# A change to a kernel

A Trainium2 kernel in raw Bass. Each change is traced through the code before it is run; then its result is given, and at the end why.

## The inputs

From the reference program:

~~~python
D_MODEL = 1024
BATCH = 1
SEQ = 256
DEPTH = 1
NSA_HEADS = 8
NSA_KV_HEADS = 2
NSA_HEAD_DIM = 64
CMP_BLOCK = 32
CMP_STRIDE = 16
CMP_HIDDEN = 256
SEL_BLOCK = 64
SEL_TOPK = 8
WINDOW = 512
Q_BLOCK = 64
FORCE_BONUS = 1e4
GLA_HEADS = 4
GLA_KEY_DIM = 64
GLA_VAL_DIM = 128
GLA_CHUNK = 64
GLA_GATE_RANK = 16
GLA_TAU = 16.0
ROPE_THETA = 500000.0
ROPE_DIM = NSA_HEAD_DIM // 4
N_EXPERTS = 32
TOP_K = 4
D_FF = 1024
SWIGLU_LIMIT = 7.0
SWIGLU_ALPHA = 1.702
EXPERT_BLOCK = 256
EPS = 1e-6
NEG_INF = -1e30
NSA_WIDTH = NSA_HEADS * NSA_HEAD_DIM
NSA_KV_WIDTH = NSA_KV_HEADS * NSA_HEAD_DIM
GLA_KEY_WIDTH = GLA_HEADS * GLA_KEY_DIM
GLA_WIDTH = GLA_HEADS * GLA_VAL_DIM
IN_SIZES = (NSA_WIDTH, NSA_KV_WIDTH, NSA_KV_WIDTH, NSA_KV_WIDTH, NSA_KV_WIDTH, NSA_KV_WIDTH, NSA_KV_WIDTH,
            NSA_HEADS * 3, GLA_KEY_WIDTH, GLA_KEY_WIDTH, GLA_WIDTH, GLA_GATE_RANK, GLA_WIDTH)
IN_WIDTH = sum(IN_SIZES)
kernel_name = 'hybrid_nsa_gla_moe_block'
~~~

The reference program's inputs, by name, type and shape:

~~~text
x: float32 [1, 256, 1024]
positions: int32 [1, 256]
norm1_g: float32 [1, 1024]
w_in: float32 [1, 1024, 2856]
nsa_q_norm_g: float32 [1, 64]
nsa_k_norm_g: float32 [1, 3, 64]
cmp_pos_k: float32 [1, 32, 64]
cmp_w1_k: float32 [1, 2048, 256]
cmp_w2_k: float32 [1, 256, 64]
cmp_pos_v: float32 [1, 32, 64]
cmp_w1_v: float32 [1, 2048, 256]
cmp_w2_v: float32 [1, 256, 64]
gla_w_gate: float32 [1, 16, 256]
gla_b_gate: float32 [1, 256]
gla_norm_g: float32 [1, 128]
w_out: float32 [1, 1024, 1024]
norm2_g: float32 [1, 1024]
w_router: float32 [1, 1024, 32]
b_router: float32 [1, 32]
w_gate_up: float32 [1, 32, 1024, 2048]
b_gate_up: float32 [1, 32, 2048]
w_down: float32 [1, 32, 1024, 1024]
b_down: float32 [1, 32, 1024]
~~~

## The kernel

This version passes the check below. Parts that the changes do not touch are left out, as marked.

~~~python
import math
import numpy as np
import concourse.bass as bass
from concourse import mybir
from contextlib import ExitStack
F32 = mybir.dt.float32
I32 = mybir.dt.int32
ALU = mybir.AluOpType
ACT = mybir.ActivationFunctionType
AX = mybir.AxisListType
P = 128
S, D = 256, 1024
NT = S // P
DK = D // P
DH = 64
HKV, G = 2, 4
HQ = HKV * G
NCMP, CST, CBL = 15, 16, 32
HID = 256
HKO = 32
NCW = HKO + NCMP
GH, DV, CH = 4, 128, 64
RANK = 16
GTAU = 16.0
E, TOPK, FF = 32, 4, 1024
# ... lines 26 to 32 left out
PROJ = [("w", 1024, 280), ("kv", 512, 512), ("q", 0, 512), ("gqk", 1304, 512), ("gv", 1816, 512), ("gr", 2344, 512)]
# ... lines 34 to 42 left out
GROUPS = [-(-(E * (r + 1) - FIRST - LAST) // NSTEP) for r in range(ROUNDS)]
# ... lines 44 to 47 left out
UP_PIECES = 2
UP_K, DN_K = DK // UP_PIECES, DK
ROWW = 2 * FF
PARTS = {5: ("part0", 3), 6: ("part1", 1), 7: ("stage6", 3), 8: ("part3", 1), 9: ("down0", 2), 10: ("part0", 6), 11: ("part1", 2),
         12: ("part2", 1)}
ALL_PARTS = (6, 2, 1, 1)
FQ = DN_K // 2
# ... lines 55 to 63 stand in the diff
PI32 = 3.1415925
RSQRT_SEED = 1597463007.0
def heads_of(u):
# ... lines 67 to 69 left out
def decoder_layer(nc, x, positions, norm1_g, w_in, nsa_q_norm_g, nsa_k_norm_g, cmp_pos_k, cmp_w1_k, cmp_w2_k,
                  cmp_pos_v, cmp_w1_v, cmp_w2_v, gla_w_gate, gla_b_gate, gla_norm_g, w_out, norm2_g,
                  w_router, b_router, w_gate_up, b_gate_up, w_down, b_down, out):
    ctx = ExitStack()
    with ctx:
        place = [(nc.sbuf_base + 31) // 32 * 32]
        def at(name, shape, dt, offset):
            return nc.alloc_sbuf_tensor_at(name, shape, dt, offset=offset)
        def sb(name, shape, dt=F32):
            words = int(np.prod(shape[1:]))
            t = at(name, shape, dt, place[0])
            place[0] += (words * 4 + 31) // 32 * 32
            return t
        stage_at = place[0]
        stage = [sb(f"stage{i}", [P, SLOTW]) for i in range(NSLOT)]
        ident = sb("ident", [P, P])
        ones = sb("ones", [P, P])
# ... lines 87 to 90 left out
        bias_t = sb("bias_t", [P, 2 * FF // P, E])
# ... lines 92 to 98 left out
        extra = sb("extra", [P, SLOTW])
        spare = [place[0] + 4 * SLOTW * i for i in range(NRING - NSLOT - 1)]
        stage += [at(f"stage{NSLOT + i}", [P, SLOTW], F32, o) for i, o in enumerate(spare)]
# ... lines 102 to 108 stand in the diff
        hidt = sb("hidt", [P, 2, CH + NCW])
        qrt = sb("qrt", [P, G, S])
        assert place[0] <= spare[1]
# ... lines 112 to 114 left out
        sta = sb("sta", [P, 2, 3, DV])
        assert place[0] <= spare[2]
        place[0] = spare[2]
        pb_at = place[0]
# ... lines 119 to 128 left out
        gv = sb("gv", [P, NT, 512])
        gr = sb("gr", [P, NT, 512])
        stage.append(at(f"stage{NRING - 1}", [P, SLOTW], F32, a_at))
# ... lines 132 to 134 left out
        pairs = [at(f"pair{q}", [P, 2 * SLOTW], F32, slot_at[a]) for q, (a, b) in enumerate(PAIRS)]
        wrt = sb("wrt", [P, DK, E])
        brt = sb("brt", [P, E])
# ... lines 138 to 151 left out
        pgw = sb("pgw", [P, NT, 2, CAP])
        pgt = sb("pgt", [P, S])
        assert place[0] <= nc.sbuf_usable_end
# ... lines 155 to 161 stand in the diff
        glag = sb("glag", [P, DV])
        wgate = sb("wgate", [RANK + 1, 256])
        glrt = sb("glrt", [RANK + 1, S])
        w2 = sb("w2", [P, 2, 2, DH])
        cmask = sb("cmask", [P, 256])
# ... lines 167 to 173 stand in the diff
        kcq = sb("kcq", [NCW, DH])
        vcs = sb("vcs", [NCW, DH])
        poss = sb("poss", [P, NT], I32)
# ... lines 177 to 179 left out
        posl = sb("posl", [16, 2, P])
        post = sb("post", [P, 2, 16])
        kct = sb("kct", [P, NCMP])
# ... lines 183 to 189 stand in the diff
        pcs = at("pcs", [P, NT, G, DH], F32, pb_at)
        sgr = at("sgr", [P, NT, 512], F32, shared)
        ot = at("ot", [P, DK, S], F32, a_at)
        gsq = at("gsq", [P, 2, 512], F32, shared + 4096)
        x1t = at("x1t", [P, DK, S], F32, b_at)
# ... lines 195 to 201 stand in the diff
        def stc(*shape):
            n = int(np.prod(shape))
            v = st[:, st_used[0]:st_used[0] + n]
# ... lines 205 to 210 left out
        ms_x, rs_x, nw_x, rq_x = stc(NT), stc(NT), stc(NT), stc(NT)
# ... lines 212 to 219 left out
        lg, lgm = stc(NT, E + TOPK), stc(NT, E + TOPK)
        top, msk, gate, lgr = stc(NT, 8), stc(NT, E), stc(NT, E), stc(NT, E)
        gsum, ntop = stc(NT), stc(NT)
        s = {n: ctx.enter_context(nc.semaphore("s_" + n)) for n in (
            "xin0 xin1 w_low grows1 grows g1_full g1t xt_full xt ms_x rsx proj_full proj small const act dve rope sin "
            "late rows_full gains glrw glrt_full glrt bias decay_full absz loga bexp dec qd qdt_full qdt at_full ats "
            "u_full sta sgr grg o_full gsq glaout kx_full kx post_full post tb h_full sigh hid ht_full hidt "
# ... lines 227 to 260 left out
        def bc(ap, n):
            return ap.unsqueeze(len(ap.shape)).to_broadcast(list(ap.shape) + [n])
# ... lines 263 to 280 left out
        def _(sp):
# ... lines 282 to 284 left out
            for i in range(NF):
                if i >= NSLOT:
                    front_used(sp, i - NSLOT)
                if i < NP:
                    name, c0, width = PROJ[i]
# ... lines 290 to 410 left out
        def _(pool):
            c = [0]
            def step(ins):
                c[0] += 1
                ins.then_inc(s["const"], 1)
                pool.wait_ge(s["const"], c[0])
            def select(t, compare_op, fill, base, pattern, mult):
                step(nc.gpsimd.affine_select(out=t, in_=t, compare_op=compare_op, fill=fill, base=base,
                                             pattern=pattern, channel_multiplier=mult))
            step(nc.gpsimd.memset(ident[:], 0.0))
            select(ident[:], ALU.not_equal, 1.0, 0, [[-1, P]], 1)
            pool.dma_start(grows2[:], norm2_g[0].rearrange("(j q) -> j q", j=UP_PIECES)).then_inc(s["grows"], 16)
            step(nc.gpsimd.memset(glrt[:], 1.0))
            step(nc.gpsimd.memset(ones[:], 1.0))
            small = [
# ... lines 426 to 439 stand in the diff
                (wrt[:].rearrange("p (j i) e -> p j (i e)", i=UP_K), w_router[0].rearrange("(j p i) e -> p j (i e)", p=P, i=UP_K)),
            ] + [(bdn[r * E:(r + 1) * E, :], b_down[0][:, 512 * (r % 2):512 * (r % 2) + 512]) for r in range(4)]
            assert len(small) == N_SMALL and len(late) == N_LATE
            pool.wait_ge(s["stage0"], 16)
            pool.wait_ge(s["ms_x"], 2)
            for dst, src in small:
                pool.dma_start(dst, src, allow_slow_non_contiguous=True).then_inc(s["small"], 16)
            for dst, src in late:
                pool.dma_start(dst, src, allow_slow_non_contiguous=True).then_inc(s["late"], 16)
# ... lines 449 to 457 stand in the diff
            step(nc.gpsimd.memset(cmask[:], 0.0))
            select(cmask[:], ALU.is_ge, NEG, P, [[-1, 2 * P]], 1)
            step(nc.gpsimd.memset(mc01[:], 1.0))
            select(mc01[:], ALU.is_ge, 0.0, 1 - CBL, [[P, NT], [-CST, NCMP]], 1)
            step(nc.gpsimd.memset(stri[:], 1.0))
            select(stri[:], ALU.is_gt, 0.0, 0, [[1, P]], -1)
            step(nc.gpsimd.iota(iota_i[:], [[1, CAP]], base=1, channel_multiplier=0))
            assert c[0] == N_CONST, c[0]
        @block.scalar
        def _(act):
# ... lines 468 to 472 left out
            def evac(n):
                name, ti = PROJ[n // NT][0], n % NT
                b = banks[PROJ_BANKS[n]]
                def scaled(dst, src):
                    return nc.scalar.activation(dst, src, ACT.Copy, scale=rs_x[:, ti:ti + 1])
# ... lines 478 to 489 left out
                else:
                    last = scaled({"gv": gv, "gr": gr}[name][:, ti, :], b[:, 0:512])
                last.then_inc(s["proj"], 1)
            def exps(u):
# ... lines 494 to 496 left out
                for h in range(HKV):
                    for n in range(heads_of(u) // HKV):
                        v = pb[:, u % 2, h, n * keys:(n + 1) * keys]
                        c = h * (heads_of(u) // HKV) + n
                        nc.scalar.activation(v, v, ACT.Exp, bias=smax[:, u, c:c + 1], scale=SCALE,
                                             accum_out=sden[:, u, c:c + 1]).then_inc(s["pexp"], 1)
            def evac_pt(u):
                if u:
                    act.wait_ge(s["pv_full"], u)
                for h in range(HKV):
                    act.wait_ge(s["pt_full"], HKV * u + h + 1)
                    nc.scalar.copy(pt[:, h, :], banks[2 + h][:]).then_inc(s["pts"], 1)
# ... lines 509 to 516 left out
            evac(0)
            evac(1)
            evac(2)
            act.wait_ge(s["const"], 3)
# ... lines 521 to 528 stand in the diff
            act.wait_ge(s["absz"], 1)
            link(nc.scalar.activation(en[:], en[:], ACT.Exp, scale=-1.0))
            nc.scalar.activation(en[:], en[:], ACT.Ln, bias=1.0).then_inc(s["absz"], 1)
            act.wait_ge(s["rope"], 1)
            nc.scalar.activation(rope[:, 2, :, :], rope[:, 0, :, :], ACT.Sin)
            nc.scalar.activation(rope[:, 3, :, :], rope[:, 0, :, :], ACT.Sin, scale=0.5).then_inc(s["sin"], 1)
# ... lines 535 to 537 left out
            for i in range(2):
                for h in range(HKV):
                    nc.scalar.copy(kx[i * DH:(i + 1) * DH, :, h, :], kvt[h * DH:(h + 1) * DH, :, :, i])\
                        .then_inc(s["kx"], 1)
            act.wait_ge(s["post_full"], 1)
            nc.scalar.copy(post[:], banks[0][:, 256:288].rearrange("p (c k) -> p c k", c=2)).then_inc(s["post"], 1)
            evac(5)
            act.wait_ge(s["decay_full"], 2)
# ... lines 546 to 554 stand in the diff
            nc.scalar.activation(gsig, gt[:, :, 0:24], ACT.Tanh, scale=0.5).then_inc(s["gsg"], 1)
            for ti in range(NT):
                act.wait_ge(s["qt_full"], ti + 1)
                nc.scalar.copy(qt[:, :, ti * P:(ti + 1) * P], banks[4 + ti][:].rearrange("p (g t) -> p g t", g=G))\
                    .then_inc(s["qt"], 1)
            act.wait_ge(s["h_full"], 2)
            for r in (0, CH):
                nc.scalar.activation(hid[r:r + NCW, :], banks[3][r:r + NCW, 0:HID], ACT.Tanh, scale=0.5)\
                    .then_inc(s["sigh"], 1)
            for ti in range(NT):
                act.wait_ge(s["qr_full"], ti + 1)
                nc.scalar.copy(qrt[:, :, ti * P:(ti + 1) * P], banks[1 + ti][:].rearrange("p (g t) -> p g t", g=G))\
                    .then_inc(s["qrt"], 1)
            act.wait_ge(s["qr_full"], 3)
            nc.scalar.copy(kst[:], banks[4][:].rearrange("p (b t) -> p b t", b=2)).then_inc(s["qrt"], 1)
            exps(0)
            act.wait_ge(s["ht_full"], 1)
            nc.scalar.copy(hidt[:], banks[5][:, 0:2 * (CH + NCW)].rearrange("p (k n) -> p k n", k=2)).then_inc(s["hidt"], 1)
# ... lines 573 to 577 left out
            nc.scalar.copy(kct[0:DH, :], banks[5][0:DH, 384:384 + NCMP])
            nc.scalar.copy(kct[DH:P, :], banks[5][0:DH, 384 + HKO:384 + NCW]).then_inc(s["kct"], 1)
            evac(8)
            for n, t in enumerate((qdt, kdt)):
                act.wait_ge(s["qdt_full"], n + 1)
                nc.scalar.copy(t[:], banks[2 + n][:].rearrange("p (h t) -> p h t", h=2)).then_inc(s["qdt"], 1)
# ... lines 584 to 594 left out
            nc.scalar.activation(sgr[:], gr[:], ACT.Tanh, scale=0.5).then_inc(s["sgr"], 1)
            act.wait_ge(s["csub"], 1)
            for h in range(HKV):
                v = pcs[:, :, :, h * HKO:h * HKO + NCMP]
                nc.scalar.activation(v, v, ACT.Exp, scale=SCALE).then_inc(s["cexp"], 1)
            evac_pt(5)
            act.wait_ge(s["pv_full"], 6)
            for ti in range(NT):
                act.wait_ge(s["pct_full"], ti + 1)
                nc.scalar.copy(pt[0:DH, ti, :], banks[2 + ti][0:DH, :]).then_inc(s["pct"], 1)
# ... lines 605 to 622 left out
            def root(ti):
                act.wait_ge(s["sd"], 2 * ti + 1)
                nc.scalar.activation(sd_y[:, ti:ti + 1], ms2[:, ti, 1:2], ACT.Sqrt, scale=1.0 / D,
                                     bias=half_y[:, ti:ti + 1]).then_inc(s["sd"], 1)
# ... lines 627 to 646 left out
            nc.scalar.activation(gate, lgr, ACT.Exp).then_inc(s["gexp"], 1)
            for half, b in enumerate((x_bank, banks[6])):
                act.wait_ge(s["xfill"], half + 1)
                nc.scalar.copy(xg[:, 256 * half:256 * (half + 1)], b[:, 0:256]).then_inc(s["xg_first"], 1)
            def glu_out(c, g=None):
                consumed(act, c, g)
                nc.scalar.copy(gu[:, 0, :].rearrange("p (i q) -> p q i", i=FQ),
                               up_banks[0][:].rearrange("p (q i) -> p q i", i=FQ)).then_inc(s["gu_hi"], 1)
            def down_out(c, g=None):
                consumed(act, c, g)
                nc.scalar.copy(ys[:], down_bank[:]).then_inc(s["ys"], 1)
            def rows_out(n):
                act.wait_ge(s["xfill"], n + 2)
                nc.scalar.copy(xg[:], x_bank[:]).then_inc(s["xrows"], 1)
            def slots_out(n):
                act.wait_ge(s["slots"], n + 1)
                nc.scalar.copy(pgt[:], x_bank[:, 0:S]).then_inc(s["pgt"], 1)
            def gate_of(n):
                act.wait_ge(s["clamp"], 2 * n + 1)
                nc.scalar.activation(sig[:], glu[:], ACT.Sigmoid, scale=ALPHA).then_inc(s["sigm"], 1)
            def step(n, it, g=None):
                glu_out(piece(n, 1), g)
                rows_out(it + 1)
                down_out(piece(n, 2), g)
                slots_out(it - 1)
                gate_of(it)
# ... lines 673 to 675 left out
            nc.scalar.copy(gtt[:], banks[6][:, 0:S]).then_inc(s["gtt"], 1)
# ... lines 677 to 694 left out
            for half in range(2):
                cols = slice(S * half, S * (half + 1))
                act.wait_ge(s["down_last"], half + 1)
                nc.scalar.copy(ys[:, cols], up_banks[half][:, 0:S]).then_inc(s["ys"], 1)
                for ti in range(NT):
                    act.wait_ge(s["comb"], last_step * NT + (half * NT + ti + 1))
                    nc.scalar.copy(yout[:, ti, cols], banks[2 * ti][:, cols]).then_inc(s["yout_act"], 1)
        @block.vector
        def _(dve):
# ... lines 704 to 724 left out
            def slots_of(n):
                if n == 1:
                    return iota_f[:].unsqueeze(1).to_broadcast([P, NT, CAP])
                return iota_f[:].unsqueeze(1).unsqueeze(1).to_broadcast([P, NT, 2, CAP])
            def one_hot(it):
                V.tensor_tensor(onehot[:], slots_of(1), place_of(posm, it, 1), ALU.is_equal).then_inc(s["oh"], 1)
                dve.wait_ge(s["oh"], it)
                V.tensor_tensor(onehot[:], onehot[:], bc(rs_y[:], CAP), ALU.mult).then_inc(s["onehot"], 1)
            def rows_in(n):
                dve.wait_ge(s["xturn"], n)
                V.tensor_tensor(xs[:].rearrange("p (b c) n -> p b c n", b=2),
                                x_bank[:].rearrange("p (c b n) -> p b c n", c=4, b=2),
                                bc(gt2[:, DK:2 * DK].rearrange("p (b c) -> p b c", b=2), CAP), ALU.mult)\
                    .then_inc(s["xs"], 1)
            def first_rows_in():
                for half, b in enumerate((x_bank, banks[6])):
                    c = slice(2 * half, 2 * (half + 1))
                    dve.wait_ge(s["xt_first"], half + 1)
                    V.tensor_tensor(xs[:].rearrange("p (b c) n -> p b c n", b=2)[:, :, c, :],
                                    b[:, 0:256].rearrange("p (c b n) -> p b c n", c=2, b=2),
                                    bc(gt2[:, DK:2 * DK].rearrange("p (b c) -> p b c", b=2)[:, :, c], CAP), ALU.mult)\
# ... lines 746 to 749 left out
            for q in range(4):
                dve.wait_ge(s["xt_full"], q + 1)
                ti, half = q // 2, q % 2
                V.tensor_tensor(xt[:, 4 * half:4 * half + 4, ti * P:(ti + 1) * P],
                                banks[q][:].rearrange("p (k t) -> p k t", k=4),
                                bc(gt2[:, 4 * half:4 * half + 4], P), ALU.mult).then_inc(s["xt"], 1)
            dve.wait_ge(s["ms_x"], NT)
            link(V.tensor_scalar(ms_x, ms_x, 1.0 / D, EPS, ALU.mult, ALU.add))
            rsqrt(ms_x, rs_x, nw_x).then_inc(s["rsx"], 1)
            dve.wait_ge(s["rsx"], 1)
            V.tensor_scalar(rq_x, rs_x, SCALE, None, ALU.mult)
            for i in range(RD // 2):
# ... lines 762 to 778 stand in the diff
                                 invf[:].unsqueeze(1).to_broadcast([P, NT, RD // 2]), ALU.mult))
            link(V.tensor_scalar(rope[:, 1, :, :], rope[:, 0, :, :], 1 / (2 * math.pi), MAGIC, ALU.mult, ALU.add))
            link(V.tensor_scalar(rope[:, 1, :, :], rope[:, 1, :, :], -MAGIC, None, ALU.add))
            for c in TWO_PI:
                link(V.scalar_tensor_tensor(out=rope[:, 0, :, :], in0=rope[:, 1, :, :], scalar=-c,
                                            in1=rope[:, 0, :, :], op0=ALU.mult, op1=ALU.add))
            V.tensor_scalar(rope[:, 0, :, :], rope[:, 0, :, :], PI32, -PI32, ALU.min, ALU.max).then_inc(s["rope"], 1)
            dve.wait_ge(s["const"], N_CONST)
# ... lines 787 to 790 left out
            V.tensor_tensor(wrt[:], wrt[:], bc(gt2[:, DK:2 * DK], E), ALU.mult)
# ... lines 792 to 794 left out
            link(V.tensor_scalar(loga[:], z, 0.0, None, ALU.min))
            dve.wait_ge(s["absz"], 2)
            V.tensor_tensor(loga[:], loga[:], en[:], ALU.subtract).then_inc(s["loga"], 1)
            dve.wait_ge(s["sin"], 1)
            link(V.tensor_tensor(rope[:, 3, :, :], rope[:, 3, :, :], rope[:, 3, :, :], ALU.mult))
            link(V.tensor_scalar(rope[:, 3, :, :], rope[:, 3, :, :], -2.0, 1.0, ALU.mult, ALU.add))
            def norm_heads(ti):
                dve.wait_ge(s["proj"], 5 + ti)
                link(V.tensor_tensor(sq[:], rr[:, ti], rr[:, ti], ALU.mult))
                link(V.tensor_reduce(ms_r[:, ti, :], sq[:], AX.X, ALU.add))
                link(V.tensor_scalar(ms_r[:, ti, :], ms_r[:, ti, :], 1.0 / DH, EPS, ALU.mult, ALU.add))
                link(rsqrt(ms_r[:, ti, :], rs_r[:, ti, :], nw_r[:, ti, :]))
                link(V.tensor_tensor(rr[:, ti], rr[:, ti], bc(rs_r[:, ti, :], DH), ALU.mult))
                V.tensor_tensor(rr[:, ti], rr[:, ti], g12[:], ALU.mult).then_inc(s["rn"], 1)
            def turn_heads(ti):
                sin = rope[:, 2, ti, :].unsqueeze(1).to_broadcast([P, 12, RD // 2])
                cos = rope[:, 3, ti, :].unsqueeze(1).to_broadcast([P, 12, RD // 2])
# ... lines 812 to 816 left out
                V.tensor_tensor(rtmp[:, 1], hi, sin, ALU.mult)
                V.tensor_tensor(rtmp[:, 2], hi, cos, ALU.mult)
                link(V.tensor_tensor(rtmp[:, 3], lo, sin, ALU.mult))
# ... lines 820 to 826 stand in the diff
            for c in range(2):
                V.memset(tb[:, c, :, NCMP:HKO], 0.0)
                for h in range(HKV):
                    steps_of = kx[:, c, h, :].rearrange("p (n k) -> p k n", k=8)
                    for half in range(2):
                        k8 = slice(8 * half, 8 * half + 8)
                        V.tensor_tensor(tb[:, c, k8, h * HKO:h * HKO + NCMP], steps_of[:, :, half:half + NCMP],
                                        bc(post[:, c, k8], NCMP), ALU.add).then_inc(s["tb"], 1)
# ... lines 835 to 837 left out
            for c, r in enumerate((0, CH)):
                dve.wait_ge(s["sigh"], c + 1)
                V.scalar_tensor_tensor(out=hid[r:r + NCW, :], in0=hid[r:r + NCW, :], scalar=1.0,
                                       in1=banks[3][r:r + NCW, 0:HID], op0=ALU.add, op1=ALU.mult).then_inc(s["hid"], 1)
            dve.wait_ge(s["gsg"], 1)
            link(V.tensor_scalar(gsig, gsig, 0.5, 0.5, ALU.mult, ALU.add))
            gates = gsig.rearrange("p t (h b) -> p t h b", b=3)
            n_soft = [0]
            def soft(u):
# ... lines 847 to 853 left out
                for h in range(HKV):
                    V.tensor_tensor(pb[:, u % 2, h, :].rearrange("p (g k) -> p g k", g=per),
                                    banks[h][:].rearrange("p (g k) -> p g k", g=per),
                                    mask.unsqueeze(1).to_broadcast([P, per, keys]), ALU.add).then_inc(s["soft"], 1)
# ... lines 858 to 861 left out
            def weigh(u):
# ... lines 863 to 870 left out
                v = pb[:, u % 2].rearrange("p h (g k) -> p (h g) k", g=per)
                V.tensor_tensor(v, v, bc(co, 512 // per), ALU.mult).then_inc(s["scaled"], 1)
            def gla_rows(ti):
# ... lines 874 to 880 stand in the diff
            soft(0)
            gla_rows(0)
            soft(1)
# ... lines 884 to 886 left out
            link(V.tensor_copy(kcn[:], banks[5][0:NCW, 256:256 + DH]))
            V.tensor_copy(vcs[:], banks[5][0:NCW, 256 + DH:256 + 2 * DH]).then_inc(s["kcn"], 1)
            link(V.tensor_tensor(kcq[:], kcn[:], kcn[:], ALU.mult))
            link(V.reduce_sum(ms_k[0:NCW, :], kcq[:], AX.X))
            link(V.tensor_scalar(ms_k[0:NCW, :], ms_k[0:NCW, :], 1.0 / DH, EPS, ALU.mult, ALU.add))
            link(rsqrt(ms_k[0:NCW, :], rs_k[0:NCW, :], nw_k[0:NCW, :]))
            V.scalar_tensor_tensor(out=kcn[:], in0=kcn[:], scalar=rs_k[0:NCW, :], in1=gk0[:],
# ... lines 894 to 900 left out
            for par in range(2):
                dve.wait_ge(s["at_full"], 1)
                V.tensor_tensor(ats[:, par].rearrange("p t h n -> p (t h) n"),
                                banks[2 + par][:].rearrange("p (a n) -> p a n", a=4),
                                tri[:].unsqueeze(1).to_broadcast([P, 4, P]), ALU.mult).then_inc(s["ats"], 1)
            weigh(4)
            soft(5)
            dve.wait_ge(s["u_full"], 1)
# ... lines 909 to 923 stand in the diff
            dve.wait_ge(s["cs_full"], 1)
            for h in range(HKV):
                v = pcs[:, :, :, h * HKO:h * HKO + NCMP]
                for ti in range(NT):
                    last = V.tensor_tensor(v[:, ti], banks[h][:, ti * 64:ti * 64 + G * NCMP]
                                           .rearrange("p (g n) -> p g n", g=G),
                                           mcneg[:, ti, :].unsqueeze(1).to_broadcast([P, G, NCMP]), ALU.add)
            link(last)
            for h in range(HKV):
# ... lines 933 to 935 left out
                last = V.tensor_tensor(v, v, bc(cm, NCMP), ALU.subtract)
            last.then_inc(s["csub"], 1)
            for h in range(HKV):
# ... lines 939 to 941 left out
                for ti in range(NT):
                    last = V.tensor_tensor(v[:, ti], v[:, ti],
                                           mc01[:, ti, :].unsqueeze(1).to_broadcast([P, G, NCMP]), ALU.mult)
                link(last)
                link(V.tensor_reduce(cd, v, AX.X, ALU.add))
# ... lines 947 to 949 left out
            for h in range(HKV):
                v = pcs[:, :, :, h * HKO:h * HKO + NCMP]
                last = V.tensor_tensor(v, v, bc(cden.rearrange("p t (h g) -> p t h g", h=HKV)[:, :, h, :], NCMP), ALU.mult)
            last.then_inc(s["pc"], 1)
            dve.wait_ge(s["sgr"], 1)
            link(V.scalar_tensor_tensor(out=gr[:], in0=sgr[:], scalar=1.0, in1=gr[:], op0=ALU.add, op1=ALU.mult))
            gr4 = gr[:].rearrange("p t (h d) -> p (t h) d", h=GH)
            V.tensor_tensor(gr4, gr4, glag[:].unsqueeze(1).to_broadcast([P, NT * GH, DV]), ALU.mult).then_inc(s["grg"], 1)
# ... lines 958 to 977 left out
            def residual(q):
# ... lines 979 to 981 left out
                V.tensor_tensor(xr[:, ti, cols], banks[2 * ti + m][:], xr[:, ti, cols], ALU.add).then_inc(s["x1"], 1)
            def half_square(ti):
                dve.wait_ge(s["sqy"], 2 * ti + 1)
                V.tensor_scalar(half_y[:, ti:ti + 1], ms2[:, ti, 0:1], 1.0 / D, EPS, ALU.mult, ALU.add).then_inc(s["sd"], 1)
# ... lines 986 to 994 left out
            def choose(ti):
# ... lines 996 to 1002 left out
                V.tensor_tensor(msk[:, ti, :], lgm[:, ti, 0:E], lg[:, ti, 0:E], ALU.not_equal).then_inc(s["msk"], 1)
# ... lines 1004 to 1015 left out
            V.tensor_tensor(lgr, lg[:, :, 0:E], bc(ntop, E), ALU.add).then_inc(s["ntop"], 1)
# ... lines 1017 to 1033 left out
            V.tensor_scalar(rounds_i[:], rounds_f[:, 0:1], float(GROUPS[0]), None, ALU.add).then_inc(s["rounds"], 1)
# ... lines 1035 to 1040 left out
            V.tensor_tensor(gate, gate, bc(gsum, E), ALU.mult).then_inc(s["gate"], 1)
# ... lines 1042 to 1046 left out
            def lin_out(c, g=None):
                consumed(dve, c, g)
                V.tensor_copy(gu[:, 1, :].rearrange("p (i q) -> p q i", i=FQ),
                              up_banks[1][:].rearrange("p (q i) -> p q i", i=FQ)).then_inc(s["gu_lo"], 1)
            def swiglu_in(n):
                bias = bias_t[:].rearrange("p (a b c) e -> p a c b e", a=2, b=2)[:, :, :, :, bass.ds(n % E, 1)]
                for a, dst, told in ((0, glu, "glu_in"), (1, lin, "lin_in")):
                    dve.wait_ge(s["up_t"], n * 2 + (a + 1))
                    V.tensor_tensor(dst[:], up_banks[a][:].rearrange("p (c b n) -> p c b n", c=4, b=2),
                                    bias[:, a].to_broadcast([P, 4, 2, CAP]), ALU.add).then_inc(s[told], 1)
# ... lines 1057 to 1071 left out
            def step(n, it, g=None):
                lin_out(piece(n, 1), g)
                dve.wait_ge(s["xfill"], it + 3)
                one_hot(it + 2)
                rows_in(it + 1)
                dve.wait_ge(s["slots"], it)
                slot_gates(it)
                swiglu_in(it)
                swiglu(it)
# ... lines 1081 to 1111 left out
        def _(pe):
            mm, tp = nc.tensor.matmul, nc.tensor.transpose
            pe.wait_ge(s["const"], 2)
            for n in range(10):
                tp(banks[7][:, 0:P], ident[:], ident[:])
            for ti in range(NT):
# ... lines 1118 to 1123 left out
                if ti == 0:
                    pe.wait_ge(s["grows1"], 16)
                    tp(banks[4][:, 0:DK], grows[:], ident[0:DK, 0:DK]).then_inc(s["g1_full"], 1)
            def project(n, part=None):
                name, c0, width = PROJ[n // NT]
                piece, ti = n // NT, n % NT
                if part != 1:
# ... lines 1131 to 1135 left out
                    elif n in (8, 9):
                        pe.wait_ge(s["qd"], n - 7)
# ... lines 1138 to 1176 left out
            def values(u):
                br, ti, half = UNITS[u]
                first = u == 0 or (ti == 1 and UNITS[u - 1][1] == 0)
                for h in range(HKV):
                    pe.wait_ge(s["pts"], HKV * u + h + 1)
                    for k in range(ti + 1):
                        v = kv[:, k, 256 + 128 * br + h * DH:256 + 128 * br + (h + 1) * DH]
                        for a in range(2):
# ... lines 1185 to 1190 left out
                            last = mm(dst, v, src, start=first and h == 0 and k == 0, stop=True, skip_group_check=True)
# ... lines 1192 to 1194 left out
            for half in range(2):
# ... lines 1196 to 1199 left out
                for ti in range(NT):
                    pe.wait_ge(s["xt"], 2 * ti + half + 1)
                    for k in range(4 * half, 4 * half + 4):
                        last = mm(banks[PROJ_BANKS[ti]][:, 0:280 + RANK], xt[:, k, ti * P:(ti + 1) * P],
# ... lines 1204 to 1208 left out
            pe.wait_ge(s["proj"], 2)
            pe.wait_ge(s["xt"], 4)
            for ti in range(NT):
# ... lines 1212 to 1228 stand in the diff
                last = mm(banks[2][:, ti * 256:(ti + 1) * 256], glrt[:, ti * P:(ti + 1) * P], wgate[:], start=True, stop=True)
            last.then_inc(s["decay_full"], 1)
            project(4)
            pe.wait_ge(s["proj"], 4)
            pe.wait_ge(s["gains"], 1)
            for c in range(2):
                for ti in range(NT):
                    last = tp(banks[3][:, (2 * c + ti) * P:(2 * c + ti + 1) * P], kv[:, ti, c * P:(c + 1) * P], ident[:])
            last.then_inc(s["kx_full"], 1)
            for c in range(2):
                last = tp(banks[0][:, 256 + 16 * c:256 + 16 * c + 16], posl[:, c, :], ident[0:16, 0:16])
            last.then_inc(s["post_full"], 1)
# ... lines 1241 to 1251 stand in the diff
                              blk2[:], start=True, stop=True)
            last.then_inc(s["decay_full"], 1)
            pe.wait_ge(s["rn"], 1)
# ... lines 1255 to 1266 left out
            pe.wait_ge(s["bexp"], 1)
# ... lines 1268 to 1271 left out
            for br in range(2):
                for ti in range(NT):
                    last = tp(banks[4][:, (2 * br + ti) * P:(2 * br + ti + 1) * P],
                              rr[:, ti, HQ + 2 * br:HQ + 2 * br + 2, :], ident[:])
# ... lines 1276 to 1304 left out
            tp(banks[5][0:DH, 384:384 + NCW], kcn[:], ident[0:NCW, 0:NCW]).then_inc(s["kct_full"], 1)
# ... lines 1306 to 1308 left out
            pe.wait_ge(s["qd"], 2)
            for n, src in enumerate((qd, kd)):
                for hp in range(2):
                    for ti in range(NT):
                        last = tp(banks[2 + n][:, hp * S + ti * P:hp * S + (ti + 1) * P], src[:, ti, hp * P:(hp + 1) * P],
                                  ident[:])
# ... lines 1315 to 1322 left out
            for ti in range(NT):
                for hp in range(2):
                    for par in range(2):
                        last = mm(banks[2 + par][:, (2 * ti + hp) * P:(2 * ti + hp + 1) * P],
                                  kdt[par * 64:par * 64 + 64, hp, ti * P:(ti + 1) * P],
                                  qdt[par * 64:par * 64 + 64, hp, ti * P:(ti + 1) * P], start=True, stop=True)
# ... lines 1329 to 1336 left out
            for first in ((0, 1), (2,)):
                for hp in range(2):
                    for ci in first:
                        ti, r = ci // 2, 64 * (ci % 2)
                        for par in range(2):
# ... lines 1342 to 1352 stand in the diff
                for g in range(G):
                    for h in range(HKV):
                        last = mm(banks[h][:, ti * 64 + g * NCMP:ti * 64 + (g + 1) * NCMP],
# ... lines 1356 to 1361 left out
            for ti in range(NT):
                for hp in range(2):
                    for par in range(2):
                        h = 2 * hp + par
                        c0 = (2 * ti + hp) * DV
                        mm(banks[6 + par][:, c0:c0 + DV], ats[:, par, ti, hp, :], gv[:, ti, h * DV:(h + 1) * DV],
                           start=ti == 0 and hp == 0, stop=True, skip_group_check=True)
            def state_part(hp):
                for ti in range(NT):
                    c0 = (2 * ti + hp) * DV
                    for j in range(2):
                        ci = 2 * ti + j
                        if ci:
                            for par in range(2):
                                last = mm(banks[6 + par][64 * j:64 * j + 64, c0:c0 + DV],
                                          qdt[par * 64:par * 64 + 64, hp, ti * P + 64 * j:ti * P + 64 * j + 64],
                                          sta[par * 64:par * 64 + 64, hp, ci - 1, :], start=False, stop=True,
                                          skip_group_check=True)
                return last
            values(5)
            pe.wait_ge(s["pc"], 1)
            for ti in range(NT):
# ... lines 1384 to 1389 stand in the diff
            def compressed_values(a, ti, swap):
                h = ti ^ swap
                return mm(banks[4 + ti][a * DH:(a + 1) * DH, h * 256:(h + 1) * 256],
# ... lines 1393 to 1405 left out
            def project_out(q, first, end):
# ... lines 1407 to 1409 left out
                for k in range(first, end):
                    last = mm(banks[2 * ti + m][:], ot[:, k, ti * P:(ti + 1) * P], front_slot(i)[:, k, :],
# ... lines 1412 to 1473 left out
            mm(banks[6][:, E:2 * E], ones[:], msk[:, 0, :], start=False, stop=True).then_inc(s["pos_full"], 1)
# ... lines 1475 to 1636 left out
            def step(n, it, g):
                up(n, it, g)
                gather(it + 1)
                down(n, it, g)
                between(it)
# ... lines 1642 to 1725 left out
~~~

## The check

Each version is built for the chip and then run in the instruction-level simulator with its race detector on. The run must end, and the outputs must be finite and agree with the reference within bounds. A version can fail by a data race, a semaphore race, a deadlock, NaN or inf, wrong values, a read of memory that it has not written, or a refusal by the build. The simulator fills memory that was never written with NaN and refuses most reads of bytes that still belong to an earlier tile.

## Change 1, to the kernel above

~~~diff
--- before.py
+++ after.py
@@ -55,9 +55,9 @@
 PROJ_BANKS = [4, 5, 6, 7, 4, 5, 6, 7, 6, 7, 6, 7]
 UNITS = [(0, 0, 0), (1, 0, 0), (0, 1, 0), (0, 1, 1), (1, 1, 0), (1, 1, 1)]
 QUARTERS = [(0, 0), (1, 0), (0, 1), (1, 1)]
-N_SMALL = 10
+N_SMALL = 13
 N_LATE = 7
-N_CONST = 20
+N_CONST = 17
 FILLER = -3e38
 MAGIC = 12582912.0
 TWO_PI = (6.28125, 0.0019340515136718750, 2 * math.pi - 6.28125 - 0.0019340515136718750)
@@ -102,7 +102,6 @@
         spare_end = place[0] + 4 * SLOTW * len(spare)
         eb = sb("eb", [P, NT, 256])
         en = sb("en", [P, NT, 256])
-        es = sb("es", [P, NT, 256])
         loga = sb("loga", [P, NT, 256])
         kst = sb("kst", [P, 2, S])
         hid = sb("hid", [P, HID])
@@ -155,7 +154,7 @@
         place[0] = shared
         rr = sb("rr", [P, NT, 12, DH])
         g12 = sb("g12", [P, 12, DH])
-        vecs = sb("vecs", [1, 4 * DH + DV + E])
+        vecs = sb("vecs", [P, 4 * DH + DV + E])
         gt = sb("gt", [P, NT, 24 + RANK])
         grows = sb("grows", [DK, P])
         grows2 = sb("grows2", [UP_PIECES, UP_K * P])
@@ -167,7 +166,6 @@
         mc01 = sb("mc01", [P, NT, NCMP])
         mcneg = sb("mcneg", [P, NT, NCMP])
         tri = sb("tri", [P, P])
-        after = sb("after", [P, P])
         blk2 = sb("blk2", [P, 2])
         gk0 = sb("gk0", [NCW, DH])
         kcn = sb("kcn", [NCW, DH])
@@ -183,7 +181,7 @@
         dect = sb("dect", [P, 2, 4])
         assert place[0] <= nc.sbuf_usable_end, (place[0], nc.sbuf_usable_end)
         junk = at("junk", [P, D], F32, pb_at)
-        brow = at("brow", [E, 2 * FF], F32, pb_at)
+        brow = at("brow", [P, 2, 256], F32, pb_at)
         sq = at("sq", [P, 12, DH], F32, pb_at)
         tb = at("tb", [P, 2, 16, NCW], F32, a_at)
         kx = at("kx", [P, 2, HKV, P], F32, a_at + 6016)
@@ -195,7 +193,7 @@
         sqx = gsq
         go = at("go", [P, NT, 512], F32, b_at)
         yout = at("yout", [P, NT, D], F32, yout_at)
-        qd, kd, kstate = eb, en, es
+        qd, kd = eb, en
         banks = [ctx.enter_context(nc.psum_tensor(f"bank{i}", [P, 512], F32)) for i in range(8)]
         up_banks, down_bank, x_bank = banks[4:6], banks[6], banks[7]
         st_used = [0]
@@ -426,14 +424,15 @@
                 (wgate[0:RANK, :], gla_w_gate[0]),
                 (wgate[RANK:RANK + 1, :], gla_b_gate[0:1, :]),
                 (poss[:], positions[0].rearrange("(t p) -> p t", p=P)),
-                (vecs[:, 0:DH], nsa_q_norm_g[0:1, :]),
-                (vecs[:, DH:4 * DH], nsa_k_norm_g.rearrange("o b d -> o (b d)")),
-                (vecs[:, 4 * DH:4 * DH + DV], gla_norm_g[0:1, :]),
-                (vecs[:, 4 * DH + DV:], b_router[0:1, :]),
-                (brow[:], b_gate_up[0]),
+                (vecs[:, 0:DH], nsa_q_norm_g[0:1, :].to_broadcast([P, DH])),
+                (vecs[:, DH:4 * DH], nsa_k_norm_g.rearrange("o b d -> o (b d)").to_broadcast([P, 3 * DH])),
+                (vecs[:, 4 * DH:4 * DH + DV], gla_norm_g[0:1, :].to_broadcast([P, DV])),
+                (vecs[:, 4 * DH + DV:], b_router[0:1, :].to_broadcast([P, E])),
                 (posl[:, 0, :], cmp_pos_k[0].rearrange("(c i) d -> c (i d)", i=2)),
                 (posl[:, 1, :], cmp_pos_v[0].rearrange("(c i) d -> c (i d)", i=2)),
             ]
+            small += [(brow[E * q:E * (q + 1), :, :], b_gate_up[0].rearrange("e (a c) -> e a c", a=2)[:, :, 256 * q:256 * (q + 1)])
+                      for q in range(4)]
             late = [
                 (w2[:, 0, :, :], split_k(cmp_w2_k[0])),
                 (w2[:, 1, :, :], split_k(cmp_w2_v[0])),
@@ -449,9 +448,6 @@
             step(nc.gpsimd.memset(tri[:], 1.0))
             select(tri[:], ALU.is_ge, 0.0, 0, [[1, P]], -1)
             step(nc.gpsimd.memset(tri[0:CH, CH:P], 0.0))
-            step(nc.gpsimd.memset(after[:], 1.0))
-            select(after[:], ALU.is_ge, 0.0, -1, [[-1, P]], 1)
-            step(nc.gpsimd.memset(after[CH:P, 0:CH], 0.0))
             step(nc.gpsimd.memset(blk2[:], 0.0))
             step(nc.gpsimd.memset(blk2[0:CH, 0:1], 1.0))
             step(nc.gpsimd.memset(blk2[CH:P, 1:2], 1.0))
@@ -521,8 +517,6 @@
             act.wait_ge(s["glrt_full"], 1)
             nc.scalar.copy(glrt[0:RANK, :], banks[0][0:RANK, 0:S]).then_inc(s["glrt"], 1)
             evac(3)
-            act.wait_ge(s["rows_full"], 2)
-            nc.scalar.copy(bias_t[:], banks[1][:].rearrange("p (k e) -> p k e", e=E)).then_inc(s["bias"], 1)
             act.wait_ge(s["decay_full"], 1)
             z = banks[2][:].rearrange("p (t n) -> p t n", t=NT)
             nc.scalar.activation(en[:], z, ACT.Abs).then_inc(s["absz"], 1)
@@ -546,9 +540,7 @@
             act.wait_ge(s["loga"], 1)
             b = banks[2][:].rearrange("p (t n) -> p t n", t=NT)
             nc.scalar.activation(eb[:], b, ACT.Exp, scale=1.0 / GTAU)
-            nc.scalar.activation(en[:], b, ACT.Exp, scale=-1.0 / GTAU)
-            nc.scalar.activation(es[:], banks[1][:].rearrange("p (t n) -> p t n", t=NT), ACT.Exp, scale=1.0 / GTAU)\
-                .then_inc(s["bexp"], 1)
+            nc.scalar.activation(en[:], b, ACT.Exp, scale=-1.0 / GTAU).then_inc(s["bexp"], 1)
             nc.scalar.activation(dect[:], banks[0][:, 300:308].rearrange("p (h c) -> p h c", h=2), ACT.Exp,
                                  scale=1.0 / GTAU).then_inc(s["dec"], 1)
             act.wait_ge(s["proj"], 2)
@@ -762,17 +754,20 @@
                 last = V.memset(invf[:, i:i + 1], float(np.exp(np.float32(-math.log(THETA)) * np.float32(2 * i) / np.float32(RD))))
             link(last)
             dve.wait_ge(s["rows_full"], 1)
-            heads = banks[3][:, 0:4 * DH].rearrange("p (b d) -> p b d", d=DH)
+            dve.wait_ge(s["small"], 16 * N_SMALL)
+            heads = vecs[:, 0:4 * DH].rearrange("p (b d) -> p b d", d=DH)
             V.tensor_copy(g12[:, 0:HQ, :], heads[:, 0:1, :].to_broadcast([P, HQ, DH]))
             for b in range(2):
                 V.tensor_copy(g12[:, HQ + 2 * b:HQ + 2 * b + 2, :], heads[:, 2 + b:3 + b, :].to_broadcast([P, 2, DH]))
-            V.tensor_copy(gk0[:], banks[3][0:NCW, DH:2 * DH])
+            V.tensor_copy(gk0[:], vecs[0:NCW, DH:2 * DH])
             V.tensor_copy(gt2[:, DK:2 * DK].rearrange("p (j i) -> p j i", i=UP_K),
                           banks[3][:, 448:448 + DK].rearrange("p (i j) -> p j i", i=UP_K))
-            V.tensor_copy(brt[:], banks[3][:, 4 * DH + DV:4 * DH + DV + E])
-            V.tensor_scalar(glag[:], banks[3][:, 4 * DH:4 * DH + DV], 0.5, None, ALU.mult).then_inc(s["gains"], 1)
+            V.tensor_copy(brt[:], vecs[:, 4 * DH + DV:4 * DH + DV + E])
+            V.tensor_scalar(glag[:], vecs[:, 4 * DH:4 * DH + DV], 0.5, None, ALU.mult).then_inc(s["gains"], 1)
             dve.wait_ge(s["gains"], 1)
             dve.wait_ge(s["small"], 16 * N_SMALL)
+            V.transpose(bias_t[:].rearrange("p (a k) e -> p a k e", a=2),
+                        brow[:].rearrange("p a (c k) -> p a k c", k=DN_K)).then_inc(s["bias"], 1)
             posf = rope[:, 4, 0, 0:NT]
             link(V.tensor_copy(posf, poss[:]))
             link(V.tensor_tensor(rope[:, 0, :, :], bc(posf, RD // 2),
@@ -820,7 +815,7 @@
                 dve.wait_ge(s["qt_full"], ti + 1)
                 V.tensor_tensor(lo, rtmp[:, 0], rtmp[:, 1], ALU.subtract).then_inc(s["qr_ready"], 1)
                 V.tensor_tensor(hi, rtmp[:, 2], rtmp[:, 3], ALU.add).then_inc(s["qr_ready"], 1)
-            dve.wait_ge(s["rows_full"], 2)
+            dve.wait_ge(s["bias"], 1)
             norm_heads(0)
             dve.wait_ge(s["kx"], 4)
             dve.wait_ge(s["post"], 1)
@@ -874,7 +869,7 @@
                 dve.wait_ge(s["bexp"], 1)
                 dve.wait_ge(s["proj_full"], 7 + ti)
                 b = banks[PROJ_BANKS[6 + ti]]
-                for t, c0, sc in ((qd, 0, rq_x), (kd, 256, rs_x), (kstate, 256, rs_x)):
+                for t, c0, sc in ((qd, 0, rq_x), (kd, 256, rs_x)):
                     last = V.scalar_tensor_tensor(out=t[:, ti, :], in0=b[:, c0:c0 + 256], scalar=sc[:, ti:ti + 1],
                                                   in1=t[:, ti, :], op0=ALU.mult, op1=ALU.mult)
                 last.then_inc(s["qd"], 1)
@@ -909,15 +904,12 @@
             dve.wait_ge(s["dec"], 1)
             for ci in range(3):
                 u = banks[2 + ci % 2][:, (ci // 2) * 256:(ci // 2) * 256 + 256].rearrange("p (h d) -> p h d", h=2)
-                if ci == 0:
-                    last = V.tensor_copy(sta[:, :, 0, :], u)
-                else:
-                    for hp in range(2):
-                        last = V.scalar_tensor_tensor(out=sta[:, hp, ci, :], in0=sta[:, hp, ci - 1, :],
-                                                      scalar=dect[:, hp, ci:ci + 1], in1=u[:, hp, :],
-                                                      op0=ALU.mult, op1=ALU.add)
-                last.then_inc(s["sta"], 1)
-                dve.wait_ge(s["sta"], ci + 1)
+                if ci:
+                    V.tensor_tensor(sta[:, :, ci, :], sta[:, :, ci - 1, :], u, ALU.add).then_inc(s["sta"], 1)
+                    dve.wait_ge(s["sta"], 2 * ci)
+                    u = sta[:, :, ci, :]
+                V.tensor_tensor(sta[:, :, ci, :], u, bc(dect[:, :, ci], DV), ALU.mult).then_inc(s["sta"], 1)
+                dve.wait_ge(s["sta"], 2 * ci + 1)
             weigh(5)
             dve.wait_ge(s["pt_full"], HKV * 5)
             link(V.memset(pcs[:], 0.0))
@@ -1212,17 +1204,10 @@
                 last = tp(banks[0][0:RANK, ti * P:(ti + 1) * P], gt[:, ti, 24:24 + RANK], ident[:])
             last.then_inc(s["glrt_full"], 1)
             project(3)
-            pe.wait_ge(s["small"], 16 * N_SMALL)
-            pe.wait_ge(s["const"], 4)
-            mm(banks[3][:, 0:4 * DH + DV + E], ones[0:1, :], vecs[:], start=True, stop=True)
             pe.wait_ge(s["grows"], 16)
             for i in range(UP_K):
                 last = tp(banks[3][:, 448 + UP_PIECES * i:448 + UP_PIECES * (i + 1)],
                           grows2.rearrange("j (q i) -> j i q", i=UP_K)[:, i, :], ident[0:UP_PIECES, 0:UP_PIECES])
-            last.then_inc(s["rows_full"], 1)
-            for k in range(2 * FF // P):
-                rows = brow[:].rearrange("e (a q b i) -> e a b i q", a=2, b=2, i=FQ)[:, k // 8, k // FQ % 2, k % FQ, :]
-                last = tp(banks[1][:, k * E:(k + 1) * E], rows, ident[0:E, 0:E])
             last.then_inc(s["rows_full"], 1)
             pe.wait_ge(s["glrt"], 1)
             for ti in range(NT):
@@ -1241,11 +1226,9 @@
             project(5)
             pe.wait_ge(s["loga"], 1)
             pe.wait_ge(s["const"], N_CONST)
-            pe.wait_ge(s["bias"], 1)
             pe.wait_ge(s["post"], 1)
             for ti in range(NT):
                 mm(banks[2][:, ti * 256:(ti + 1) * 256], tri[:], loga[:, ti, :], start=True, stop=True)
-                mm(banks[1][:, ti * 256:(ti + 1) * 256], after[:], loga[:, ti, :], start=True, stop=True)
             for ti in range(NT):
                 for hp in range(2):
                     last = mm(banks[0][:, 300 + hp * 4 + ti * 2:300 + hp * 4 + ti * 2 + 2], loga[:, ti, hp * P:(hp + 1) * P],
@@ -1342,11 +1325,11 @@
                             h = 2 * hp + par
                             c0 = (ci // 2) * 256 + hp * DV
                             last = mm(banks[2 + ci % 2][par * 64:par * 64 + 64, c0:c0 + DV],
-                                      kstate[r:r + 64, ti, h * 64:(h + 1) * 64], gv[r:r + 64, ti, h * DV:(h + 1) * DV],
+                                      kd[r:r + 64, ti, h * 64:(h + 1) * 64], gv[r:r + 64, ti, h * DV:(h + 1) * DV],
                                       start=True, stop=True)
             last.then_inc(s["u_full"], 1)
             project(11, 1)
-            pe.wait_ge(s["sta"], 3)
+            pe.wait_ge(s["sta"], 4)
             turned(4)
             pe.wait_ge(s["soft"], HKV * 6)
             for ti in range(NT):
@@ -1384,6 +1367,7 @@
                 for g in range(G):
                     last = tp(banks[2 + ti][0:DH, g * P:(g + 1) * P], pcs[:, ti, g, :], ident[:])
                 last.then_inc(s["pct_full"], 1)
+            pe.wait_ge(s["sta"], 5)
             state_part(0)
             state_part(1).then_inc(s["o_full"], 1)
             pe.wait_ge(s["pct"], 2)
~~~

### Trace

1. Hunks in order.
 - Constants: N_SMALL 10 to 13, N_CONST 20 to 17.
 - SBUF: `es` and `after` removed; `vecs` becomes [P, 416]; `brow` becomes [P, 2, 256] at `pb_at`; the name `kstate` goes.
 - Pool: vector loads broadcast to 128 partitions; `brow` loaded by four DMAs; three `after` steps removed.
 - ACT: the `bias_t` evacuation from bank 1 and the `es` exponential removed; `bexp` moves to the `en` instruction.
 - DVE: gains read `vecs` instead of bank 3; a `small` wait is added; `V.transpose` writes `bias_t` and increments `bias`; `rows_full` 2 becomes `bias` 1; `gla_rows` loses kstate; the `sta` recurrence is rewritten.
 - PE: the waits on `small` and `const` 4, the ones matmul, the bias transposes, the `bias` wait and the `after` matmuls removed; `kd` replaces `kstate`; `sta` waits are 4 and 5.

2. Counts. `small` holds two wgate entries, poss, four vecs, two posl: 9, plus four brow loads is 13, so `assert len(small) == N_SMALL` holds. Const steps: ident 2, glrt 1, ones 1, tri 3, blk2 3, cmask 2, mc01 2, stri 2, iota 1, in all 17. Both constants agree.

3. Space. `vecs` grows only in partitions; its bytes per partition stay 416*4. `es` and `after` are removed and `brow` shrinks from 8192 to 2048 bytes per partition at a fixed offset. No growth, so no sum is needed.

4. Is the transposed bias in the old layout? Load q puts `b_gate_up[e, a*1024 + 256q + j]` at partition 32q+e. The view `p a (c k) -> p a k c` with DN_K = 8 gives c 32 values, so each (a, k) is one 32-column block. The Trainium skill's VectorE page says the transpose works on independent 32x32 blocks. Then bias_t[32q+c, 8a+k, e] = b_gate_up[e, 1024a + 256q + 8c + k] = b_gate_up[e, 1024a + 8p + k]. The old PE form had `(a q b i)` with b=2, i=4, giving 1024a + 8p + 4b + i in column 8a + 4b + i. The two are identical. Both operands are fp32 in SBUF and start at partition 0.

5. Is `brow` overwritten too early at `pb_at`? `junk` was there; Pool loads after `pool.wait_ge(s["ms_x"], 2)`. The next visible writer is `sq` in `norm_heads(0)`, now behind `dve.wait_ge(s["bias"], 1)`, which the transpose increments. The transpose itself follows the `small` wait on DVE. Closed.

6. Are the gains' new reads covered? `dve.wait_ge(s["small"], 16 * N_SMALL)` stands before `heads = vecs[...]`, and 208 is all thirteen increments, so every vecs load has landed. Columns match the old ones: glag at 4*DH, brt at 4*DH+DV, gk0 at DH:2*DH. The gt2 copy still reads bank 3 columns 448 to 455 after `rows_full` 1, which the last grows2 transpose now increments. The broadcast sources in DRAM repeat rows; the DMA page allows a source to repeat. Closed.

7. Does the state recurrence still agree? The old one was S = S*dec + k*exp(total-b)v. The new one uses kd = k*exp(-b): S = (S + kd v)*dec, with dec = exp(total). Equal, chunk 0 included, where `u` is multiplied by dect[:, :, 0]. Increments: ci=0 gives 1; ci=1 gives 2, waits 2, then 3 and waits 3; ci=2 gives 4 and 5 with waits 4 and 5. Each sum has one PSUM operand.

8. Are the `sta` waits of PE enough? After value 4 the last PSUM read of `u` (ci=2's add) is complete, so banks 2 and 3 can be reused. `state_part` reads all three `sta` states, and `pe.wait_ge(s["sta"], 5)` stands in front of it. Closed.

9. Are `kd` reads and `bexp` fine? `pe.wait_ge(s["qd"], 2)` comes before the transposes and the u matmuls on the PE queue. The bexp increment sits on the second of two ACT instructions, and the ScalarE queue is strict FIFO per the PSUM page; eb is the earlier one. DVE waits `bexp` 1 before scaling either buffer. No fault is found there.

10. The removed PE block now: which reads did the wait `pe.wait_ge(s["small"], 16 * N_SMALL)` cover besides `vecs` and `brow`? Later on PE come `posl` and `wgate`, both written by `small` DMAs. `ones` was covered by `const` 4, and its remaining printed reader comes after PE's `const` N_CONST wait.
 - `posl`: its transposes follow `pe.wait_ge(s["gains"], 1)`. DVE raises `gains` after its own full `small` wait, so the order reaches PE. Closed.
 - `wgate`: the read is `mm(banks[2][:, ti * 256:(ti + 1) * 256], glrt[:, ti * P:(ti + 1) * P], wgate[:], ...)`, after `project(3)`, `pe.wait_ge(s["grows"], 16)`, two-row transposes and `pe.wait_ge(s["glrt"], 1)`. `gains` is waited only later, after `project(4)`.

11. Does another wait carry the wgate loads to that matmul?
 - `grows` counts the grows2 DMA, issued by Pool before the small loop. The DMA page says that queue order does not order completion, and an earlier DMA could not vouch for later ones anyway.
 - `glrt` comes from ACT's copy of bank 0, after evac(0) to evac(2), `const` 3 and `glrt_full`. `const` 3 is reached before Pool issues the small loads.
 - `glrt_full` comes from PE itself, behind `proj` 2 and `xt` 4. The xt multiplies on DVE come before DVE's first printed `small` wait.
 - `rows_full` is a signal from PE, not a wait on it; DVE's `small` wait behind it is not returned to PE until `gains`.
 So no printed edge runs from the two wgate DMAs to this matmul. Parts of `project` and `evac` are left out; their printed parts hold no wait on `small`.

12. Consequences. The two wgate DMAs write SBUF from the Pool queue, after `stage0` and `ms_x` only, and PE reads the same bytes for ti=0 and ti=1 without an order. For timing, wgate is first in the list and may well land before the matmul, so values may be right in a given run. If it lands late, unwritten rows would be read. The missing order exists in both cases, and the race detector is on.

13. Rest, briefly. Bank 1 loses both the bias transposes and the `after` product, so the removed `bias` wait on PE has no bank to protect. No new PSUM overlap appears in bank 3: the grows2 transposes follow `xt` 4, and the kx transposes follow `gains`.

14. Weighing: the layout, the recurrence, the counts and the aliasing close. The one fault left is the `wgate` read, whose only order was PE's removed `small` wait. It is unordered on every schedule visible in the printed lines, while a stale read is only possible. The forecast is a data race between the small DMAs to `wgate` and the gate matmul.

Verdict before the run: it fails with a data race (chance of passing: 8 in 100).

### Result

The version read memory that it had not written, or went out of bounds.

~~~text
RuntimeError: Attempt to read data for sbuf tensor wgate_120 (id: 77) accessed memory that's uninitialized
~~~

## Trying a fix

Steps 10 to 12 found this fault: `wgate_120` is `wgate`, read by the gate matmul before its `small` loads landed. PE needs `small` at 16 * N_SMALL again. Placed after `glrt`, the wait leaves `rows_full` independent of it, and no other printed reader lacks the order.

~~~diff
--- before.py
+++ after.py
@@ -1211,4 +1211,5 @@
             last.then_inc(s["rows_full"], 1)
             pe.wait_ge(s["glrt"], 1)
+            pe.wait_ge(s["small"], 16 * N_SMALL)
             for ti in range(NT):
                 last = mm(banks[2][:, ti * 256:(ti + 1) * 256], glrt[:, ti * P:(ti + 1) * P], wgate[:], start=True, stop=True)
~~~

The wait for 208 counts all thirteen loads, both `wgate` pieces included, directly before the only printed read. The loads depend on `stage0` and `ms_x`, not on this PE position, so no cycle arises and no count changes. The remaining risk is a fault that the early stop hid, such as the multi-dimensional patterns of `V.transpose` or a reader in the left-out lines; the trace closed the printed ones, so passing is likely. Chance of passing: 87 in 100.

The patched version passed the check.

The patched version passed in the simulator and was not run on a chip. The patch cures the fault: the full count precedes the `wgate` read. PE now also waits there for the eleven other loads; a semaphore of their own for the two `wgate` loads could avoid that. The removed matmuls, `es` and the bias transposes on PE stay gone. No hunk was tested alone.

## Why change 1 failed

A read needs an order after the write that fills its bytes. The rule comes from the code and the Trainium skill's DMA page, which gives the full completion count as the sign that the data has landed. Before the change, PE's own `small` wait ahead of the ones matmul gave this order to the gate matmul too. A chip has the same missing order and could multiply by whatever the bytes of `wgate` held before (not run).

The trace in hindsight. Steps 10 and 11 found the unordered `wgate` read; steps 12 and 14 chose the wrong way of failing. Step 12 assumed "wgate is first in the list and may well land before the matmul", and step 14 called a stale read "only possible". No time was estimated.

The printed code made a late landing plausible: the loads begin only after `pool.wait_ge(s["ms_x"], 2)`, and the Trainium skill's DMA page gives about 2 µs of fixed cost for a DMA. PE no longer paused for them. These bytes also had no earlier printed writer under that name, so an early read meets unwritten memory, which the simulator refuses. That made a read of unwritten memory the better forecast, though the exact timing could not be settled by reading.

The patched version passed, so no other change in the hunks stopped the check. The counts of 13 and 17 and the `sta` values up to 5 also recount correctly.

To carry over. When a removed block takes a semaphore wait with it, list every later access that relied on the wait, on that engine and on any engine that its later signals order. If the awaited write is the first one to the bytes, an early read can surface as uninitialized memory before any race is reported.
